# A change to a kernel

A Trainium2 kernel in raw Bass. Each change is traced through the code before it is run; then its result is given, and at the end why.

## The inputs

From the reference program:

~~~python
D_MODEL = 1024
BATCH = 1
SEQ = 256
DEPTH = 2
HEAD_DIM = 64
A_Q_HEADS = 8
A_KV_HEADS = 2
A_GROUP = A_Q_HEADS // A_KV_HEADS
WINDOW = 128
BLOCK = 128
ROPE_THETA = 500000.0
ROPE_DIM = HEAD_DIM // 4
A_WIDTH = A_Q_HEADS * HEAD_DIM
KV_WIDTH = A_KV_HEADS * HEAD_DIM
B_GROUPS = 8
B_GROUP_DIM = 64
B_WIDTH = B_GROUPS * B_GROUP_DIM
CHUNK = 128
EVEN_IN_WIDTH = A_WIDTH + 2 * KV_WIDTH + 2 * B_WIDTH
EVEN_MIX_WIDTH = A_WIDTH + B_WIDTH
POOL_WINDOWS = (2, 4, 8, 16)
POOL_GROUPS = len(POOL_WINDOWS)
POOL_WIDTH = D_MODEL
POOL_GROUP_DIM = POOL_WIDTH // POOL_GROUPS
MEM_LEN = 256
X_HEADS = 4
X_HEAD_DIM = D_MODEL // X_HEADS
N_EXPERTS = 16
N_EXPERT_GROUPS = 4
EXPERTS_PER_GROUP = N_EXPERTS // N_EXPERT_GROUPS
TOP_K = 2
D_EXPERT = D_MODEL // 2
ALPHA = (2.0 * DEPTH) ** 0.25
BETA = (8.0 * DEPTH) ** -0.25
LN_EPS = 1e-5
GRID_W = 64
CTX_LEN = 256
N_MIXERS = 3
Q_BLOCK = 128
ROPE_BASE = 10000.0
NORM_EPS = 1e-6
DIFF_DH = 64
DIFF_HEADS = D_MODEL // (2 * DIFF_DH)
def setup_inputs(seed=0):
    out = dict(first_inputs(seed))
    for name, value in second_inputs(seed + 1).items():
        if name != "x":
            out[name + "_2"] = value
    return out
def setup_inputs(seed=0):
    import zlib
    import numpy as np
    out = dict(_drawn_inputs(seed))
    spreads = {}
    factors = {'l0_sinks': 8.0,
     'l0_sgu_ln_b': 5.392,
     'ada_b_2': 3.25,
     'norm1_g_2': 8.0,
     'norm2_g_2': 6.848,
     'diff_q_norm_2': 8.0,
     'diff_k_norm_2': 8.0,
     'diff_lambda_q1_2': 64.0,
     'diff_lambda_k1_2': 64.0,
     'diff_lambda_q2_2': 8.0,
     'diff_lambda_k2_2': 8.0,
     'diff_subln_2': 8.0,
     'gqa_q_norm_2': 8.0,
     'gqa_k_norm_2': 8.0}
    for name, (base, spread) in spreads.items():
        noise = np.random.default_rng([zlib.crc32(name.encode()), seed]).standard_normal(out[name].shape)
        drawn = base * np.exp(spread * noise) if base else spread * noise
        out[name] = jnp.asarray(drawn.astype(out[name].dtype))
    for name, factor in factors.items():
        out[name] = (out[name] * factor).astype(out[name].dtype)
    return out
~~~

## The kernel

This version passes the check below. Parts that the changes do not touch are left out, as marked.

~~~python
from contextlib import ExitStack
import math
import numpy as np
import concourse.bass as bass
from concourse import mybir
F32 = mybir.dt.float32
F32R = mybir.dt.float32r
I32 = mybir.dt.int32
ACT = mybir.ActivationFunctionType
ALU = mybir.AluOpType
AXX = mybir.AxisListType.X
P = 128
TOK = 256
NT = TOK // P
D = 1024
KC = D // P
# ... lines 17 to 19 left out
F_EXPERT, N_EXP = 512, 16
# ... lines 21 to 61 left out
def landed(s):
    kinds = [kind for kind, _ in SEQUENCE[s % RAW:s + 1:RAW]]
# ... lines 64 to 76 left out
class Count:
# ... lines 78 to 82 left out
    def get(self, name):
        return self.n.get(name, 0)
    def add(self, name, k=1):
        self.n[name] = self.get(name) + k
    def at(self, name, offset=0):
        value = self.get(name) + offset
        return value if self.i is None else self.i * self.stride[name] + value
    def enter(self, i):
        self.i, self.entered = i, dict(self.n)
    def lo(self, n):
        return n + 1 if self.i is None else self.i * LOOP_TILES + n + 1
# ... lines 94 to 102 left out
def build(nc, A, out):
    ctx = ExitStack()
    with ctx:
# ... lines 106 to 117 left out
        X = sb("X", [P, NT, D])
# ... lines 119 to 128 left out
        PB = sb("PB", [P, 4, 512])
        PT = sb("PT", [P, 2, 4, TOK])
        PRM = sb("PRM", [P, 2, D])
        TAB = sb("TAB", [P, 512])
# ... lines 133 to 139 left out
        rw_hi = sb("rw_hi", [P, KC, N_EXP], F32R)
# ... lines 141 to 163 left out
        PS = ctx.enter_context(nc.psum_tensor("PS", [P, 8, 512], F32))
# ... lines 165 to 169 left out
        wb_full, wb_freed = sem("wb_full"), sem("wb_freed")
        y_freed = sem("y_freed")
# ... lines 172 to 185 left out
        prm_used = sem("prm_used")
        ada_used = sem("ada_used")
        mod_ready = sem("mod_ready")
        fill_freed = sem("fill_freed")
        head_copied, head_summed, head_root = sem("head_copied"), sem("head_summed"), sem("head_root")
        mod_out, mod_in = sem("mod_out"), sem("mod_in")
        input_landed, bias_landed = sem("input_landed"), sem("bias_landed")
        route_ready = sem("route_ready")
        moe_landed = [sem(f"moe_landed{i}") for i in range(MOE_RING)]
        expert_sems = ["used",
                       "made", "x_full", "x_ready",
                       "map_full", "map_ready",
                       "silu_done", "h_ready",
                       "ht_full", "ht_ready",
                       "o_hi", "o_ready",
                       "y_full"]
        gs = [{name: sem(f"l{layer}_{name}") for name in expert_sems} for layer in range(2)]
        result_ready = sem("result_ready")
        out_done = sem("out_done")
        PBf = PB[:, :, :].rearrange("p a b -> p (a b)")
        KTf = KT[:, :, :].rearrange("p a b -> p (a b)")
        Vf = V[:, :, :].rearrange("p a b -> p (a b)")
        PTf = PT[:, :, :, :].rearrange("p a b c -> p (a b c)")
        PRMf = PRM[:, :, :].rearrange("p a b -> p (a b)")
        rtf = rt[:, :, :, :].rearrange("p a b c -> p (a b c)")
        mod_sums = [PTf[:, 1024 * layer + 512:1024 * layer + 1024] for layer in range(2)]
        mod_staged = [QT[0:96, 0, layer * P:(layer + 1) * P] for layer in range(2)]
        mod_bank = PS[:, 7, :]
        QTf = QT[:, :, :].rearrange("p a b -> p (a b)")
# ... lines 215 to 220 stand in the diff
        XC = HC
        head_squares = [PB[:, j, :] for j in range(2)]
        head_rows = [PB[:, 2 + j, :] for j in range(2)]
        head_rstd = [PTf[:, j * 512:(j + 1) * 512] for j in range(2)]
        head_terms = [PTf[:, (2 + j) * 512:(3 + j) * 512] for j in range(2)]
        def q_column(kind, i, g):
            t, at = (i // 8, 2 * (i % 8) + g) if kind == "diff" else (i % 2, i // 2)
            return q_scale[:, t, at:at + 1]
        def q_bank(k_tiles):
            return head_bank(k_tiles, 0)
        def head_bank(j, what):
            return PS[:, 2 * (j % 2) + what, :]
        silu_buf = PBf[:, 0:512].rearrange("p (s t) -> p s t", s=2)
        he_buf = PBf[:, 512:1024].rearrange("p (s t) -> p s t", s=2)
        Hf = H[:, :, :].rearrange("p a b -> p (a b)")
        moe_extra = [Hf[:, 0:TILE], Hf[:, TILE:2 * TILE], Vf[:, 0:TILE], Vf[:, TILE:2 * TILE]]
        xe = [KTf[:, j * D:(j + 1) * D].rearrange("p (k s) -> p k s", s=P) for j in range(2)]
        hid_t = KTf[:, 2048:2560].rearrange("p (j s) -> p j s", s=P)
        onehot = PBf[:, 0:256].rearrange("p (t e s) -> p t e s", t=NT, e=2)
        onehot_t = PBf[:, 0:256].rearrange("p (t s) -> p t s", t=NT)
        hid_silu = PBf[:, 512:1024]
        hid = PBf[:, 1024:1536]
        slot_map = at_lo[:, 2:4, :]
        o_parts = [at_hi[:, 4 * j:4 * j + 4, :].rearrange("p a b -> p (a b)") for j in range(2)]
        Xk = X[:, :, :].rearrange("p t (c q i) -> p t c i q", c=4, i=2)
        all_xt = PTf.rearrange("p (k s) -> p k s", s=TOK)
        all_silu = QT[:, :, :].rearrange("p a b -> p (a b)")
        all_h = KTf[:, 0:2048]
        all_ht = KTf[:, 2048:4096].rearrange("p (e j s) -> p e j s", e=2, j=4)
# ... lines 250 to 304 left out
        for _, n, rows in mod_parts:
            loads.append((mod_sums[0][rows, :], bias[0, n]))
# ... lines 307 to 309 left out
        def _(sp):
            c = Count()
            def slot_wait(s):
# ... lines 313 to 315 left out
                elif s >= RAW:
# ... lines 317 to 320 left out
            def mods_until(end):
                while c.get("ada") < end:
# ... lines 323 to 325 left out
                    rows = ada[layer].rearrange("(i r) (g w) -> i (r g) w", r=32, g=4)
                    sp.dma_start(raw[:, s % RAW, 0:MOD_COLS], rows[i]).then_inc(raw_landed[s % RAW], 16)
                    c.add("ada")
            def load(pieces):
# ... lines 330 to 333 left out
                for dst, src in pieces(raw[:, slot, :]):
                    sp.dma_start(dst, src).then_inc(raw_landed[slot], 16)
# ... lines 336 to 349 left out
            def gated(gate, up, down, n_f, late):
# ... lines 351 to 374 left out
                if late is not None:
# ... lines 376 to 384 left out
            def moe(layer):
# ... lines 386 to 389 left out
                def load_expert(rows):
# ... lines 391 to 394 left out
                    elif MOE_RAW <= slot < MOE_EXTRA:
                        slot_wait(order_of(dense) + at - MOE_RAW)
                    elif MOE_EXTRA <= slot < 12:
# ... lines 398 to 401 left out
                    for j in range(2):
                        sp.dma_start(t[:, j * D:(j + 1) * D], rows[j]).then_inc(moe_landed[slot], 16)
# ... lines 404 to 435 left out
            sp.dma_start(X[:, :, :], A["x"][0].rearrange("(t p) d -> p t d", p=P)).then_inc(input_landed, 16)
            gemm(A["l0_w_in"], 0, D)
            for dst, src in loads[N_COLIN:]:
                sp.dma_start(dst, src, allow_slow_non_contiguous=True).then_inc(setup_landed, 16)
            for layer in range(2):
# ... lines 441 to 444 left out
                else:
                    cols512(A["l1_w_in"], 0)
                    modulation_columns(0)
                    sp.dma_start(HL, A["ctx_2"][0].rearrange("(t p) d -> p t d", p=P)).then_inc(x_landed, 16)
                    cols512(A["l1_w_in"], 512)
                    for _, n, rows in mod_parts:
                        sp.dma_start(mod_sums[1][rows, :], bias[1, n]).then_inc(bias_landed, 16)
# ... lines 452 to 481 left out
            sp.dma_start(out[0].rearrange("(t p) d -> p t d", p=P), X[:, :, :]).then_inc(out_done, 16)
# ... lines 483 to 485 left out
        def _(pool):
# ... lines 487 to 496 left out
            def lo_until(end, head=0):
                for _ in range(head):
                    lo()
                loops = (end - c.get("tile")) // LOOP_TILES
                with pool.Fori(0, loops) as i:
                    c.enter(i)
                    for _ in range(LOOP_TILES):
                        lo()
                    c.leave(loops)
                while c.get("tile") < end:
# ... lines 507 to 509 left out
        def _(pe):
            c = Count()
            def mods(end):
                if 0 == c.get("ada") < end:
                    pe.wait_ge(wb_freed, 7)
                while c.get("ada") < end:
# ... lines 516 to 520 left out
                                        raw[:, s % RAW, n * 512:(n + 1) * 512], start=a % MOD_TILES == 0, stop=a % MOD_TILES == MOD_TILES - 1)
                    ins.then_inc(ada_used, 1)
                    c.add("ada")
            def tile_wait():
                if c.get("tile") < MOE_AT[1]:
                    mods(ADA_USED[c.get("tile")])
                pe.wait_ge(lo_done, c.lo(c.get("tile")))
                slot = c.get("tile") % RING
                return w_hi[:, slot, :], w_lo[:, slot, :]
            def tile_end(ins):
                ins.then_inc(tile_used, 1)
                c.add("tile")
            def wb_wait():
                if c.get("wb") >= 3:
                    pe.wait_ge(wb_freed, c.at("wb", -2 if c.get("wb") < WB_FIRST else -3))
                bank = PS[:, wb_bank(c.get("wb")), :]
                c.add("wb")
                return bank
            def y_wait(pairs=1):
                if c.get("y") + pairs > 2:
                    pe.wait_ge(y_freed, c.get("y") + pairs - 2)
                at = c.get("y")
                c.add("y", pairs)
                return at % 2
            def parts(dst, s_hi, s_lo, m_hi, m_lo, first, last):
                pe.matmul(dst, s_hi, m_hi, start=first, stop=False)
                pe.matmul(dst, s_hi, m_lo, start=False, stop=False)
                return pe.matmul(dst, s_lo, m_hi, start=False, stop=last)
            def at_wait():
                pe.wait_ge(wb_freed, c.at("wb"))
# ... lines 551 to 565 stand in the diff
                x_hi, x_lo = ats[at]
                for group in range(groups):
                    pair = y_wait()
                    tiles = width * KC // TILE
                    for h in range(tiles):
                        hi, lo = tile_wait()
                        nk = KC // tiles
                        rows_apart = by_rows and group == groups - 1 and h == tiles - 1
                        order = [(kk, t) for t in range(NT) for kk in range(nk)] if rows_apart else \
                            [(kk, t) for kk in range(nk) for t in range(NT)]
                        for kk, t in order:
                            k = h * nk + kk
                            ins = parts(PS[:, 2 * pair + t, 0:width],
                                        x_hi[:, k, t * P:(t + 1) * P], x_lo[:, k, t * P:(t + 1) * P],
                                        hi[:, kk * width:(kk + 1) * width], lo[:, kk * width:(kk + 1) * width],
                                        k == 0, k == KC - 1)
                            if rows_apart and (kk, t) == (nk - 1, 0):
                                ins.then_inc(rows_full, 1)
                        tile_end(ins)
            def gemm_t(tiles, at=0, own_bank=None):
                x_hi, x_lo = ats[at]
                for _ in range(tiles):
                    bank = wb_wait() if own_bank is None else own_bank
                    hi, lo = tile_wait()
                    for m in range(2):
                        for k in range(KC):
                            w0 = k * 256 + m * P
                            ins = parts(bank[:, m * TOK:(m + 1) * TOK], hi[:, w0:w0 + P], lo[:, w0:w0 + P],
                                        x_hi[:, k, :], x_lo[:, k, :], k == 0, k == KC - 1)
                    tile_end(ins)
            def heads_t(k_tiles, q_tiles, wide, turned, at=0, odd=0):
                freed, free = c.get("wb"), c.get("y")
                def sums(j):
                    c.add("head")
                    if j == 0:
                        pe.wait_ge(y_freed, free)
# ... lines 602 to 623 left out
            def tables(wide):
                transpose_src()
                bank = wb_wait()
                for j in range(4):
                    src = TAB[:, j % 2 * 256 + j // 2 * P:j % 2 * 256 + j // 2 * P + P] if wide else PB[:, 0, j * P:(j + 1) * P]
                    ins = pe.transpose(bank[:, j * P:(j + 1) * P], src, ident[:, :])
                ins.then_inc(wb_full, 1)
                c.add("wb", 1 - wide)
            def gemm_late(groups):
                for _ in range(groups):
# ... lines 634 to 642 left out
            def gated(n_f, at=0, between=None, late=None, last=None, by_rows=False):
# ... lines 644 to 654 left out
                def dn(first, end):
# ... lines 656 to 662 left out
                    rows_apart = by_rows and end
                    for j, t in [(j, t) for t in range(NT) for j in range(2)] if rows_apart else \
# ... lines 665 to 667 left out
                        for n in range(2):
                            at = j * D + n * 512
                            ins = parts(PS[:, 2 * ((pair + n) % 2) + t, :], s_hi, s_lo, hi[:, at:at + 512],
                                        lo[:, at:at + 512], first and j == 0, end and j == 1)
# ... lines 672 to 682 left out
                if between is not None:
                    to_at(between, wait=False)
                with pe.Fori(0, loops) as i:
                    c.enter(i)
                    for _ in range(4):
                        step()
                    c.leave(loops)
                if late is not None:
                    gemm_late(late)
                for _ in range(1 + 4 * loops, steps):
                    step()
                if last is not None:
                    to_at(last, wait=False)
                dn(False, True)
            def attention(n, s_groups, scores, n_chunks, pv, fill=None, queries_last=False):
                pe.wait_ge(y_freed, c.get("y"))
# ... lines 699 to 711 left out
                def prob(i, _):
                    return PB[:, i % 4, :] if s_groups == 1 else PB[:, 2 * (i % 2), :]
                base = c.get("t")
                for it in range(n + 3):
# ... lines 716 to 726 left out
                    if fill is not None:
# ... lines 728 to 741 left out
            to_at(X)
# ... lines 743 to 750 left out
                pe.wait_ge(mod_in, 32 * (layer + 1))
                bank = wb_wait()
                pe.transpose(bank[:, 0:96], mod_staged[layer], ident[0:96, 0:96]).then_inc(wb_full, 1)
                c.add("wb", layer)
            def head_gains():
                bank = wb_wait()
                pe.transpose(bank[:, 0:G_COLS], gain_in[:, :], ident[0:G_COLS, 0:G_COLS]).then_inc(wb_full, 1)
                at_wait()
                bank = wb_wait()
                for wide in range(2):
                    ins = pe.matmul(bank[:, 2 * wide:2 * wide + 2], swap[wide][:, :], gains[:, 0, 2 * wide:2 * wide + 2],
                                    start=True, stop=True)
                ins.then_inc(wb_full, 1)
            def diff_attention(path):
                nk = TOK * (1 + path)
                def scores(i, m, bank):
                    t, h = divmod(i, 8)
                    r = slice(64 * m, 64 * m + 64)
                    return pe.matmul(bank[:, 0:nk], QT[r, h, t * P:(t + 1) * P], KT[r, h, 0:nk], start=True, stop=True)
                state = {}
                def pv(i):
                    h = i % 8
                    if h % 4 == 0:
                        state["bank"] = o_bank()
                    for kc in range(nk // P):
                        ins = pe.matmul(state["bank"][:, (h % 4) * P:(h % 4 + 1) * P], PT[:, i % 2, kc, 0:P],
                                        V[:, kc, h * P:(h + 1) * P], start=kc == 0, stop=kc == nk // P - 1)
                    if h % 4 == 3:
                        ins.then_inc(o_full, 1)
                attention(16, 2, scores, lambda i: nk // P, pv, queries_last=True)
# ... lines 781 to 788 stand in the diff
                at_wait()
                gemm(1)
                to_at(HC, wait=False)
                gemm(1)
                at_wait()
                gemm(1, at=1)
# ... lines 795 to 801 stand in the diff
                gated(F_FFN // P, between=V[:, 2:4, :], by_rows=True)
                heads_t(1, 0, 1, False, at=1, odd=1)
                gemm(1, 256, at=1)
            def cross(layer):
                if layer == 1:
                    to_at(H, wait=False)
                    mods(45)
                    at_wait()
                    gemm_t(4)
                gemm(2)
                mods((20, 52)[layer])
                to_at(X, wait=False)
                mods((21, 53)[layer])
                at_wait()
                gemm_t(4)
                def scores(i, _, bank):
                    h, t = divmod(i, 2)
                    for j in range(2):
                        ins = pe.matmul(bank[:, 0:TOK], QT[:, 2 * h + j, t * P:(t + 1) * P], KT[:, 2 * h + j, 0:TOK],
                                        start=j == 0, stop=j == 1)
                    return ins
                def pv(i):
                    h, t = divmod(i, 2)
                    if t == 0:
                        return
                    bank = o_bank()
                    for dc in range(2):
                        for kc in range(2):
                            at = h * 256 + dc * P
                            ins = pe.matmul(bank[:, dc * TOK:(dc + 1) * TOK], V[:, kc, at:at + P], PT[:, h % 2, kc, :],
                                            start=kc == 0, stop=kc == 1)
                    ins.then_inc(o_full, 1)
                attention(8, 1, scores, lambda i: 2, pv, lambda it: mods((23, 54)[layer] + min((it + 1) // 2, 4)))
                pe.wait_ge(y_freed, c.get("y"))
# ... lines 836 to 842 stand in the diff
                for k in range(KC):
                    ins = parts(bank[0:N_EXP, 0:TOK], rw_hi[:, k, :], rw_lo[:, k, :], at_hi[:, k, :], at_lo[:, k, :],
                                k == 0, k == KC - 1)
                ins.then_inc(wb_full, 1)
                transpose_src()
                bank = wb_wait()
                for t in range(NT):
# ... lines 850 to 855 stand in the diff
                for at, pairs in enumerate((((upto, 0),), ((ones, 0), (upto, 1)), ((ones, 0), (ones, 1)))):
                    for j, (w, t) in enumerate(pairs):
# ... lines 858 to 863 stand in the diff
                pe.wait_ge(wb_freed, c.get("wb"))
                pe.wait_ge(mod_ready, 3 * (layer + 1))
                if layer == 1:
                    assert c.get("wb") == WB_FIRST, c.get("wb")
                with pe.If(most <= SLOTS):
                    experts_gathered(layer, pair)
                with pe.Else():
                    experts_all(layer, pair)
            def expert_tiles(layer, at):
                tiles = []
                for m in (at, at + 1):
                    slot = m % MOE_RING
                    in_layer = len(range(slot, MOE_TILES, MOE_RING))
                    pe.wait_ge(moe_landed[slot], 32 * (layer * in_layer + m // MOE_RING + 1))
                    tiles.append(moe_slot(m, layer))
                return tiles
            def experts_gathered(layer, pair):
                g = gs[layer]
                def y_bank(n, t):
                    return PS[:, 2 * ((pair + n) % 2) + t, :]
                def gather(p):
                    pe.wait_ge(g["made"], p + 1)
                    if p >= 2:
                        pe.wait_ge(g["o_ready"], p - 1)
                    for k in range(KC):
                        for t in range(NT):
                            ins = pe.matmul(PS[:, 6 + k // 4, (k % 4) * P:(k % 4 + 1) * P], Xk[:, t, k // 2, k % 2, :],
                                            onehot_t[:, t, :], start=t == 0, stop=t == NT - 1)
                    ins.then_inc(g["x_full"], 1)
# ... lines 893 to 1016 left out
            for layer in range(2):
                if layer == 0:
# ... lines 1019 to 1031 left out
                    def scores(i, _, bank):
# ... lines 1033 to 1038 left out
                    def pv(i):
                        t, h = divmod(i, 8)
                        if h == 0:
                            state["bank"] = PS[:, 0, :]
                            if t:
                                pe.wait_ge(y_freed, c.get("y"))
# ... lines 1045 to 1059 left out
                    to_at(mem_rows, wait=False)
# ... lines 1061 to 1063 left out
                    pe.wait_ge(y_freed, c.get("y"))
# ... lines 1065 to 1079 left out
                else:
                    mods(34)
                    to_at(X, wait=False)
# ... lines 1083 to 1085 left out
                    gemm(1)
                    mods(36)
                    to_at(HL, wait=False)
                    gemm(1)
                    transpose_src()
                    pe.wait_ge(tab_landed, 16 * 6)
                    for j2 in range(4):
                        bank = wb_wait()
                        for j in (2 * j2, 2 * j2 + 1):
                            for s in range(NT):
                                ins = pe.matmul(bank[:, (j % 2) * TOK:(j % 2 + 1) * TOK], H[:, s, j * P:(j + 1) * P],
                                                BAND[:, s, j2, :], start=s == 0, stop=s == NT - 1)
                        ins.then_inc(wb_full, 1)
                    mods(38)
                    at_wait()
                    hi, lo = tile_wait()
                    for g in range(4):
                        bank = wb_wait()
                        for m in range(2):
                            for cc in range(2):
                                at = (2 * g + cc) * 256 + m * P
                                ins = parts(bank[:, m * TOK:(m + 1) * TOK], hi[:, at:at + P], lo[:, at:at + P],
                                            at_hi[:, 2 * g + cc, :], at_lo[:, 2 * g + cc, :], cc == 0, cc == 1)
                        if g < 3:
                            ins.then_inc(wb_full, 1)
                    tile_end(ins)
                    mods(40)
                    at_wait()
                gemm(2, at=1 - layer)
# ... lines 1115 to 1121 stand in the diff
            def scores(i, _, bank):
                h, t = divmod(i, 2)
                return pe.matmul(bank, QT[:, h, t * P:(t + 1) * P], KT[:, h // 4, :], start=True, stop=True)
            state = {}
            def pv(i):
                h, t = divmod(i, 2)
                if t == 0:
                    return
                if h % 2 == 0:
                    state["bank"] = o_bank()
                for kc in range(4):
                    ins = pe.matmul(state["bank"][:, (h % 2) * TOK:(h % 2 + 1) * TOK],
                                    V[:, kc, (h // 4) * P:(h // 4 + 1) * P], PT[:, h % 2, kc, :],
                                    start=kc == 0, stop=kc == 3)
                if h % 2 == 1:
                    ins.then_inc(o_full, 1)
# ... lines 1138 to 1144 stand in the diff
            c = Count()
            c.n["limit"] = MOE_AT[0]
            def split():
                n = c.get("split")
                i = c.i
                s = order_of(n)
                use = landed(s)
                act.wait_ge(raw_landed[s % RAW], use if i is None else i * (32 * LOOP_TILES // RAW) + use)
                if n >= RING:
                    used = n - RING + 1
                    act.wait_ge(tile_used, used if i is None else i * LOOP_TILES + used)
                for layer in range(2):
                    if i is None and 0 <= n - MOE_AT[layer] < RING:
                        act.wait_ge(gs[layer]["used"], MOE_TILES - 8)
                nc.scalar.activation(w_hi[:, n % RING, :], raw[:, s % RAW, :], ACT.Copy).then_inc(hi_done, 1)
                c.add("split")
            def ahead(more=RING):
                while c.get("split") < min(c.get("tile") + more, c.get("limit")):
                    split()
            def tiles(n):
                for _ in range(n):
                    c.add("tile")
                    ahead()
            def full():
                ahead()
                c.add("full")
                act.wait_ge(wb_full, c.get("full"))
            def bank():
                b = PS[:, wb_bank(c.get("wb")), :]
                c.add("wb")
                return b
            def prm():
# ... lines 1177 to 1180 left out
                for j, src in prm_loads[n]:
                    if isinstance(src, tuple):
                        for m, s in enumerate(src):
                            act.dma_start(PRM[:, 0, m * 512:(m + 1) * 512], rowb(s)).then_inc(prm_landed, 16)
                    else:
                        act.dma_start(PRM[:, j, :], src).then_inc(prm_landed, 16)
# ... lines 1187 to 1194 left out
            def hi_of(dst, src):
                nc.scalar.activation(dst, src, ACT.Copy).then_inc(hi_evac, 1)
            def to_at(affine=None, at=0):
                for t in range(NT):
                    for h in range(2):
                        dst = ats[at][0][:, 4 * h:4 * h + 4, t * P:(t + 1) * P]
                        if affine is not None and h:
                            full()
                            b = bank().rearrange("p (k t) -> p k t", k=4)
                            tmp = PBf[:, (2 * t + 1) * 512:(2 * t + 2) * 512].rearrange("p (k t) -> p k t", k=4)
                            for k in range(4):
                                ins = nc.scalar.activation(tmp[:, k, :], b[:, k, :], ACT.Identity, scale=affA[:, 4 + k:5 + k],
                                                           bias=affine[:, 4 + k:5 + k])
                            ins.then_inc(act_step, 1)
                            c.add("own")
                            act.wait_ge(act_step, 1 + c.get("own"))
                            hi_of(dst, tmp)
                        elif affine is not None:
                            ahead()
                            bank()
                            c.add("full")
                            c.add("aff")
                            act.wait_ge(aff_ready, c.get("aff"))
                            hi_of(dst, PBf[:, 2 * t * 512:(2 * t + 1) * 512].rearrange("p (k t) -> p k t", k=4))
                        else:
                            full()
                            hi_of(dst, bank().rearrange("p (k t) -> p k t", k=4))
# ... lines 1222 to 1224 left out
            def gated(n_f, between=None, late=None, last=None):
# ... lines 1226 to 1243 left out
                if between is not None:
                    between()
                with act.Fori(0, loops) as i:
                    c.enter(i)
                    before = c.get("split")
                    for _ in range(4):
# ... lines 1250 to 1253 left out
                if late is not None:
                    late()
                for _ in range(1 + 4 * loops, steps):
                    step()
                if last is not None:
# ... lines 1259 to 1261 left out
            def attention(n, s_groups, nk, kind, scale, o_at=None, evac=None, chunks=None, fill=None):
                def e(i):
# ... lines 1264 to 1267 left out
                    for g in range(s_groups):
# ... lines 1269 to 1275 left out
                        else:
                            ins = nc.scalar.activation(p, b[:, 0:w], ACT.Exp, bias=s[:, 0:1], accum_out=s[:, 1:2],
                                                       scale=scale if scale is not None else q_column(kind, i, g))
# ... lines 1279 to 1291 left out
                for it in range(n + 3):
# ... lines 1293 to 1302 left out
                    if fill is not None:
# ... lines 1304 to 1344 left out
            def rms(rows=X):
                for t in range(NT):
                    stat()
                    nc.scalar.activation(PTf[:, 0:D], rows[:, t, :], ACT.Square, accum_out=ms[:, t:t + 1]).then_inc(act_step, 1)
# ... lines 1349 to 1352 left out
            for dst, src in loads[:N_COLIN]:
                act.dma_start(dst, src, allow_slow_non_contiguous=True).then_inc(colin_landed, 16)
# ... lines 1355 to 1364 left out
            def mod_to_dram(layer):
                act.wait_ge(mod_ready, 3 * (layer + 1))
                for cnd, n, rows in mod_parts:
                    act.dma_start(mods_grid[cnd, layer, n], mod_sums[layer][rows, :]).then_inc(mod_out, 16)
# ... lines 1369 to 1455 left out
            for layer in range(2):
                if layer == 0:
# ... lines 1458 to 1466 left out
                    hi_of(rw_hi[:, :, :], rw[:, :, :])
# ... lines 1468 to 1492 left out
                else:
# ... lines 1494 to 1496 left out
                    rms(HL)
# ... lines 1498 to 1573 left out
        def _(dve):
# ... lines 1575 to 1582 left out
            def y_done(ins):
                ins.then_inc(y_freed, 1)
                c.add("y")
                dve.wait_ge(y_freed, c.get("y"))
# ... lines 1587 to 1596 left out
            def lo_of(dst, src, hi):
                return dve.tensor_tensor(dst, src, hi.bitcast(F32), ALU.subtract)
# ... lines 1599 to 1605 left out
            def ready(ins):
                ins.then_inc(src_ready, 1)
                c.add("src")
                dve.wait_ge(src_ready, c.get("src"))
# ... lines 1610 to 1614 left out
            def to_at(A8=None, B8=None, at=0):
                quarters = [(t, h) for t in range(NT) for h in range(2)]
                freed_before = c.get("wb")
                banks = []
                def scale(j):
                    h = quarters[j][1]
                    tmp = PBf[:, j * 512:(j + 1) * 512].rearrange("p (k t) -> p k t", k=4)
                    if A8 is not None and h == 1:
                        c.add("full")
                        bank()
                        banks.append(tmp)
                        return
                    full()
                    banks.append(bank().rearrange("p (k t) -> p k t", k=4))
                    if A8 is not None:
                        for i in range(4):
                            k = 4 * h + i
                            ins = dve.tensor_scalar(tmp[:, i, :], banks[j][:, i, :], A8[:, k:k + 1], B8[:, k:k + 1],
                                                    ALU.mult, ALU.add)
                        ins.then_inc(aff_ready, 1)
                        c.add("aff")
                        banks[j] = tmp
                def lo(j):
                    t, h = quarters[j]
                    sl = (slice(None), slice(4 * h, 4 * h + 4), slice(t * P, (t + 1) * P))
                    hi_wait()
                    lo_of(ats[at][1][sl], banks[j], ats[at][0][sl]).then_inc(wb_freed, 1)
                    dve.wait_ge(wb_freed, freed_before + j + 1)
                for j in range(len(quarters) + 1):
                    if j < len(quarters):
                        scale(j)
                    if j:
                        lo(j - 1)
            def prm_wait():
                n = c.get("prm")
                need = sum(sum(len(s) if isinstance(s, tuple) else 1 for _, s in prm_loads[j]) for j in range(n + 1))
                dve.wait_ge(prm_landed, 16 * need)
                c.add("prm")
            def rows_apart():
                c.add("rows")
                dve.wait_ge(rows_full, c.get("rows"))
            def residual_norm(per_pair, signal=True, between=None, banks_first=False, by_rows=False):
                first = c.get("y")
                def add(p, t):
                    x = X[:, t, p * 512:(p + 1) * 512]
# ... lines 1660 to 1664 left out
                def stats(p, t):
                    D1(dve.bn_stats(bn[:, t, p, :], X[:, t, p * 512:(p + 1) * 512]))
                def centre(t):
# ... lines 1668 to 1670 left out
                    D1(dve.scalar_tensor_tensor(X[:, t, :], X[:, t, :], hs[:, t, 0:1], PRM[:, 0, :], ALU.subtract, ALU.mult))
                def scale(t):
                    done()
                    D1(dve.reciprocal(mv[:, t, 1:2], mv[:, t, 0:1]))
                    (ready if signal else D1)(dve.scalar_tensor_tensor(X[:, t, :], X[:, t, :], mv[:, t, 1:2], PRM[:, 1, :],
# ... lines 1676 to 1693 left out
                if between is not None:
# ... lines 1695 to 1702 left out
                if between is None:
# ... lines 1704 to 1714 left out
            def residual_late():
                prm_wait()
                for p in range(2):
                    tiles(2)
                    part = slice(p * 512, (p + 1) * 512)
                    for t in range(NT):
                        gated_rows = QTf[:, (2 * p + t) * 512:(2 * p + t + 1) * 512]
                        freed(dve.tensor_tensor(gated_rows, bank(), PRM[:, 0, part], ALU.mult))
                        ins = dve.tensor_tensor(X[:, t, part], X[:, t, part], gated_rows, ALU.add)
# ... lines 1724 to 1728 left out
            def residual_gate(per_pair, to_rms=True, rows=X, scratch=PBf, by_rows=False):
# ... lines 1730 to 1733 left out
                for j in range(len(order) + 1):
                    if j < len(order):
# ... lines 1736 to 1738 left out
                        elif by_rows and per_pair and p == t == 1:
                            tiles(per_pair)
                        elif by_rows and not per_pair and t == 1 and p == 0:
                            c.add("tile")
                            dve.wait_ge(tile_used, c.get("tile"))
                        elif per_pair and p not in seen:
# ... lines 1745 to 1748 left out
                        if j == last_of_pair[p]:
                            ins.then_inc(y_freed, 1)
                            c.add("y")
                            gated_by[j] = (y_freed, c.get("y"))
# ... lines 1753 to 1756 left out
                    if j:
                        p, t = order[j - 1]
                        dve.wait_ge(*gated_by[j - 1])
                        x = rows[:, t, p * 512:(p + 1) * 512]
# ... lines 1761 to 1769 left out
            def rms_to_h(asked=False, rows=HL, src=X):
                if not asked:
                    for _ in range(NT):
                        ask(dve.tensor_copy(hs[:, 0, 0:1], hs[:, 0, 0:1]))
                for t in range(NT):
                    done()
                    D1(dve.reciprocal(mv[:, 0, 1:2], ms[:, 2 + t:3 + t]))
                    ready(dve.tensor_scalar(rows[:, t, :], src[:, t, :], mv[:, 0, 1:2], None, ALU.mult))
# ... lines 1778 to 1783 left out
            def y_to(dsts, width=512, per=2):
                pair = c.get("y")
                tiles(per)
                for t in range(NT):
                    ins = dve.tensor_copy(dsts[t], ybank(pair, t)[:, 0:width])
                    if t == NT - 1:
                        ins.then_inc(y_freed, 1)
# ... lines 1791 to 1794 left out
            def settled():
                dve.wait_ge(dve_step, c.get("step"))
                dve.wait_ge(stat_ready, c.get("ask"))
                dve.wait_ge(y_freed, c.get("y"))
            def head_norm(n, dh, at, gain, signal=False, first=0, nt=NT):
# ... lines 1800 to 1807 left out
                D1(dve.tensor_tensor(v, v, stats[2].unsqueeze(3).to_broadcast([P, nt, n, dh]), ALU.mult))
                for t in range(nt):
                    g = bc[:, gain:gain + dh].unsqueeze(1).to_broadcast([P, n, dh])
                    (ready if signal else D1)(dve.tensor_tensor(v[:, t, :, :], v[:, t, :, :], g, ALU.mult))
            def heads_t(k_dsts, q_dsts, gain, wide, turned):
                first, freed_before = c.get("head"), c.get("wb")
                for j, dst in enumerate(k_dsts + q_dsts):
# ... lines 1815 to 1825 left out
                    if turned:
                        terms = [term.rearrange("p (b t) -> p b t", b=2) for term in head_terms]
                        for part, src in ((0, b), (1, head_bank(j, 1).rearrange("p (b t) -> p b t", b=2))):
                            D1(dve.scalar_tensor_tensor(terms[part], src, gains[:, part, own:own + 1],
                                                        TAB[:, part * TOK:(part + 1) * TOK].unsqueeze(1).to_broadcast([P, 2, TOK]),
# ... lines 1831 to 1836 left out
                    elif j < len(k_dsts):
# ... lines 1838 to 1849 left out
            def tables(wide):
                if wide:
                    ready(dve.tensor_copy(hs[:, 0, 0:1], hs[:, 0, 0:1]))
                else:
                    for cs in range(2):
                        src = TAB[:, 0:256].rearrange("p (t c d) -> p t c d", t=NT, c=2)[:, :, cs, :]
                        (ready if cs else D1)(dve.tensor_copy(PB[:, 0, cs * 256:(cs + 1) * 256].rearrange("p (t m d) -> p t m d", t=NT, m=2),
                                                              src.unsqueeze(2).to_broadcast([P, NT, 2, 64])))
# ... lines 1858 to 1867 left out
            def gated(n_f, between=None, late=None, last=None, by_rows=False):
# ... lines 1869 to 1887 left out
                if between is not None:
                    between()
                with dve.Fori(0, loops) as i:
                    c.enter(i)
                    for _ in range(4):
                        step()
                    c.leave(loops)
                if late is not None:
                    late()
                for _ in range(1 + 4 * loops, steps):
                    step()
                if last is not None:
# ... lines 1900 to 1903 left out
            def attention(n, s_groups, nk, kind, scale, o_at, o_evac):
# ... lines 1905 to 1917 left out
                def m(i):
# ... lines 1919 to 1922 left out
                    for g in range(s_groups):
# ... lines 1924 to 1936 left out
                        else:
                            D1(dve.tensor_reduce(s[:, 3:4], b[:, 0:w], AXX, ALU.max))
                            ins = dve.tensor_scalar(s[:, 0:1], s[:, 3:4], scale if scale is not None else q_column(kind, i, g),
# ... lines 1940 to 1974 left out
            def o_split(dst_hi, dst_lo, k, own_bank=None):
                b = (ybank(c.get("y"), 0) if own_bank is None else own_bank).rearrange("p (k q) -> p k q", k=k)
# ... lines 1977 to 1983 left out
            D1(dve.tensor_copy(select[0:32, 0:P].rearrange("p (r g) -> p r g", g=4),
                               ident[0:32, 0:32].unsqueeze(2).to_broadcast([32, 32, 4])))
# ... lines 1986 to 1989 left out
            for _ in range(NT):
                ready(dve.tensor_copy(hs[:, 0, 0:1], hs[:, 0, 0:1]))
            to_at()
            for wide in range(2):
                quarter = (16, 32)[wide]
                dst = swap[wide][:, :].rearrange("p (a b q) -> p a b q", b=2, q=quarter)
                src = ident[:, :].rearrange("p (a b q) -> p a b q", b=2, q=quarter)
                for b in range(2):
                    D1(dve.tensor_copy(dst[:, :, b, :], src[:, :, 1 - b, :]))
# ... lines 1999 to 2003 left out
            def spread():
# ... lines 2005 to 2008 left out
                rep_c = bank()[:, 0:64].rearrange("p (c i) -> p i c", c=2).unsqueeze(3).to_broadcast([P, MOD_TILES, 2, 4])
                own_g = select[:, P:P + 4].unsqueeze(1).unsqueeze(1).to_broadcast([P, MOD_TILES, 2, 4])
# ... lines 2011 to 2034 left out
            def mod_sum(layer):
# ... lines 2036 to 2038 left out
                for n in range(3):
                    rows = slice(32 * n, 32 * n + 8)
                    dve.tensor_tensor(mod_sums[layer][rows, :], mod_sums[layer][rows, :], mod_bank[rows, :], ALU.add)\
                        .then_inc(mod_ready, 1)
            def diff_attention(path):
                nk = TOK * (1 + path)
                def o_evac(i):
# ... lines 2046 to 2050 left out
                    y_done(dve.tensor_tensor((HC, HL)[path][:, t, (h // 4) * 512:(h // 4 + 1) * 512].rearrange("p (h d) -> p h d", h=4),
                                             ybank(c.get("y"), 0).rearrange("p (h d) -> p h d", h=4),
                                             head_weights[:, own].unsqueeze(2).to_broadcast([P, 4, P]), ALU.mult))
                attention(16, 2, lambda i: nk, "diff", None, lambda i: i % 4 == 3, o_evac)
                dve.wait_ge(y_freed, c.get("y"))
                for t in range(NT):
                    head_norm(8, P, D * (1 - path), B_SUB, signal=True, first=t, nt=1)
            def context_and_latents():
# ... lines 2059 to 2079 left out
                residual_gate(2, rows=XC)
                a, b8 = affine_of(1, 0, 1)
                rms_to_h(asked=True, rows=HL, src=XC)
# ... lines 2083 to 2091 left out
                residual_gate(0, rows=XC, scratch=QTf)
                a, b8 = affine_of(1, 1, 0)
                rms_to_h(asked=True, rows=V[:, 2:4, :], src=XC)
# ... lines 2095 to 2102 left out
            def cross(layer):
                if layer == 1:
                    dve.wait_ge(x_landed, 48)
                    for _ in range(NT):
# ... lines 2107 to 2124 left out
            def rank_of(v, rank):
                g = v.shape[1]
                larger, equal = (PBf[:, j * 256:j * 256 + g * 16].rearrange("p (g j i) -> p g j i", j=4, i=4) for j in range(2))
                other, this = v.unsqueeze(2).to_broadcast([P, g, 4, 4]), v.unsqueeze(3).to_broadcast([P, g, 4, 4])
                before = bc[:, B_BEFORE:B_BEFORE + 16].rearrange("p (j i) -> p j i", j=4).unsqueeze(1).to_broadcast([P, g, 4, 4])
# ... lines 2130 to 2134 left out
            def router(layer):
# ... lines 2136 to 2145 left out
                freed(dve.tensor_tensor(R(1), b, small(0).to_broadcast([P, NT, N_EXP]), ALU.subtract))
# ... lines 2147 to 2151 left out
                D1(dve.tensor_tensor(R(1), R(1), small(0, 1).to_broadcast([P, NT, N_EXP]), ALU.mult))
                D1(dve.tensor_tensor(R(2), R(1), bc[:, B_RBIAS:B_RBIAS + N_EXP].unsqueeze(1).to_broadcast([P, NT, N_EXP]), ALU.add))
# ... lines 2154 to 2163 left out
                D1(dve.tensor_tensor(rank.rearrange("p (t g) e -> p t g e", t=NT), rank.rearrange("p (t g) e -> p t g e", t=NT),
                                     grank.unsqueeze(3).to_broadcast([P, NT, 4, 4]), ALU.mult))
# ... lines 2166 to 2168 left out
                ready(dve.tensor_tensor(R(11), R(4), small(0, 1).to_broadcast([P, NT, N_EXP]), ALU.mult))
# ... lines 2170 to 2177 left out
            def experts_gathered(layer):
                g = gs[layer]
                def made(p):
                    shape = [P, NT, 2, SLOTS]
                    dve.tensor_tensor(onehot, TAB[:, T_IOTA:T_IOTA + SLOTS].unsqueeze(1).unsqueeze(1).to_broadcast(shape),
                                      rt[:, 9, :, 2 * p:2 * p + 2].unsqueeze(3).to_broadcast(shape), ALU.is_equal)\
# ... lines 2184 to 2243 left out
            for layer in range(2):
                if layer == 1:
# ... lines 2246 to 2249 left out
                    rms_to_h(rows=HL, src=HL)
                    lambda_column()
                    to_at(a, b8, 1)
                if layer == 0:
# ... lines 2254 to 2270 left out
                    for g2 in range(2):
                        full()
                        freed(dve.tensor_tensor(WT[:, 4 * g2:4 * g2 + 4, :], bank().rearrange("p (g t) -> p g t", g=4),
                                          TAB[:, 256:384].unsqueeze(1).to_broadcast([P, 4, P]), ALU.mult))
                    hi_wait()
                    D1(lo_of(rw_lo[:, :, :], rw[:, :, :], rw_hi[:, :, :]))
                    for t in range(NT):
                        v = H[:, t, 0:640].rearrange("p (h d) -> p h d", h=10)
                        cos = trig[:, 2, t, :].unsqueeze(1).to_broadcast([P, 10, 8])
                        sin = trig[:, 3, t, :].unsqueeze(1).to_broadcast([P, 10, 8])
# ... lines 2281 to 2300 left out
                    for _ in range(NT):
# ... lines 2302 to 2311 left out
                    for t in range(NT):
# ... lines 2313 to 2316 left out
                        D1(dve.tensor_tensor(v, v, hs[:, 0, 0:8].unsqueeze(2).to_broadcast([P, 8, 64]), ALU.subtract))
# ... lines 2318 to 2322 left out
                        D1(dve.tensor_tensor(v, v, hs[:, 2, 0:8].unsqueeze(2).to_broadcast([P, 8, 64]), ALU.mult))
# ... lines 2324 to 2326 left out
                    for t in range(NT):
# ... lines 2328 to 2330 left out
                        freed(dve.tensor_tensor(sq, b, col[:, C_SGUB:C_SGUB + 8].unsqueeze(2).to_broadcast([P, 8, 64]), ALU.add))
# ... lines 2332 to 2431 left out
~~~

## The check

Each version is built for the chip and then run in the instruction-level simulator with its race detector on. The run must end, and the outputs must be finite and agree with the reference within bounds. A version can fail by a data race, a semaphore race, a deadlock, NaN or inf, wrong values, a read of memory that it has not written, or a refusal by the build. The simulator fills memory that was never written with NaN and refuses most reads of bytes that still belong to an earlier tile.

## Change 1, to the kernel above

~~~diff
--- before.py
+++ after.py
@@ -215,6 +215,8 @@
         ats = [(at_hi, at_lo), (at2_hi, at2_lo)]
         sgu_raw = KTf[:, 2048:3072].rearrange("p (g s) -> p g s", g=8)
         fill_bank = PS[:, 2, :]
+        rehearsed = rw_hi[:, :, :].rearrange("p k e -> p (k e)")
+        rehearsed_4 = rehearsed.unsqueeze(1).to_broadcast([P, 4, P])
         WT = QTf[:, 1024:2048].rearrange("p (g t) -> p g t", g=8)
         mem_rows = V[:, 2:4, :]
         HL, HC = H[:, :, 0:D], H[:, :, D:2 * D]
@@ -551,15 +553,24 @@
             def transpose_src(n=1):
                 c.add("src", n)
                 pe.wait_ge(src_ready, c.get("src"))
-            def to_at(src, wait=True):
+            def rehearse(n):
+                if c.get("y") > 1:
+                    pe.wait_ge(y_freed, c.get("y") - 1)
+                for _ in range(n):
+                    pe.matmul(PS[:, 2 * (c.get("y") % 2), :].rearrange("p (a b) -> p a b", b=P), rehearsed, rehearsed_4,
+                              start=True, stop=True)
+            def to_at(src, wait=True, idle={}):
                 for t in range(NT):
+                    rehearse(idle.get((t, "rows"), 0))
                     transpose_src()
                     for h in range(2):
+                        rehearse(idle.get((t, h), 0))
                         bank = wb_wait()
                         for j in range(4):
                             k = 4 * h + j
                             ins = pe.transpose(bank[:, j * P:(j + 1) * P], src[:, t, k * P:(k + 1) * P], ident[:, :])
                         ins.then_inc(wb_full, 1)
+                rehearse(idle.get("end", 0))
                 if wait:
                     at_wait()
             def gemm(groups, width=512, at=0, by_rows=False):
@@ -781,8 +792,9 @@
             def context_and_latents():
                 gemm(2, at=1)
                 heads_t(4, 0, 0, False, at=1)
-                to_at(HL, wait=False)
+                to_at(HL, wait=False, idle={(1, 0): 9, (1, 1): 9, "end": 5})
                 columns(1)
+                rehearse(6)
                 heads_t(0, 4, 0, False, at=1)
                 diff_attention(0)
                 pe.wait_ge(y_freed, c.get("y"))
@@ -795,7 +807,7 @@
                 tables(0)
                 gemm(1, at=1)
                 heads_t(4, 4, 0, True)
-                to_at(HL, wait=False)
+                to_at(HL, wait=False, idle={(1, 1): 6, "end": 11})
                 diff_attention(1)
                 gated(F_FFN // P, at=1, between=HL, late=2, last=HL)
                 at_wait()
@@ -836,7 +848,7 @@
                 gemm(2, by_rows=True)
             def moe(layer):
                 mods(MOD_TILES * layer + 31)
-                to_at(X, wait=False)
+                to_at(X, wait=False, idle={(1, "rows"): 9, (1, 1): 5})
                 mods(MOD_TILES * (layer + 1))
                 at_wait()
                 bank = wb_wait()
@@ -850,6 +862,7 @@
                     ins = pe.transpose(bank[:, t * N_EXP:(t + 1) * N_EXP], PBf[0:N_EXP, t * P:(t + 1) * P],
                                        ident[0:N_EXP, 0:N_EXP])
                 ins.then_inc(wb_full, 1)
+                rehearse(25)
                 transpose_src()
                 bank = wb_wait()
                 upto, ones = TAB[:, 256:384], TAB[:, 383:384].to_broadcast([P, P])
@@ -858,6 +871,7 @@
                         ins = pe.matmul(bank[:, at * N_EXP:(at + 1) * N_EXP], w, rt[:, 3, t, :], start=j == 0,
                                         stop=j == len(pairs) - 1)
                 ins.then_inc(wb_full, 1)
+                rehearse(7)
                 pe.wait_ge(route_ready, layer + 1)
                 most = pe.value_load(route[0:1, 0:1], min_val=0, max_val=TOK)
                 pair = y_wait(2)
@@ -1115,7 +1129,7 @@
                 cross(layer)
                 moe(layer)
             context_and_latents()
-            to_at(HL)
+            to_at(HL, idle={"end": 30})
             gemm(1, 256)
             tables(1)
             heads_t(1, 4, 1, True)
@@ -1138,7 +1152,7 @@
             attention(16, 1, scores, lambda i: 4, pv, queries_last=True)
             pe.wait_ge(y_freed, c.get("y"))
             gemm(2, by_rows=True)
-            to_at(HL)
+            to_at(HL, idle={(0, "rows"): 22, "end": 20})
             gated(F_FFN // P, by_rows=True)
         @block.scalar
         def _(act):
~~~

### Trace

1. Hunks in order.
 - `rehearsed` views `rw_hi` (F32R, KC*16 = 128 columns) and `rehearsed_4` broadcasts it to [P, 4, 128].
 - `rehearse(n)` issues n matmuls into `PS[:, 2 * (c.get("y") % 2), :]`, bank 0 or 2, after a wait on `y_freed`. `to_at` gains `idle` hooks before the row wait, before each `wb_wait`, and at the end.
 - `context_and_latents`: hooks (1,0):9, (1,1):9, end:5; `rehearse(6)`; later (1,1):6, end:11.
 - `moe`: hooks (1,"rows"):9, (1,1):5; `rehearse(25)`; `rehearse(7)`.
 - Tail: end:30, then (0,"rows"):22 and end:20.

2. Operand legality. The stationary operand is [P,128], the moving operand 4*128 = 512 columns, and the output 512 fp32, exactly one 2 KiB bank. Both inputs are in SBUF with the same dtype. The zero step is in a later free dimension, so dim 0 still steps partitions. No refusal is visible.

3. Are the `rw_hi` bytes written before the first read? The first `rehearse` is in `moe(0)`. ACT writes them in layer 0 by `hi_of(rw_hi[:, :, :], rw[:, :, :])`. DVE then does `hi_wait()` and the `rw_lo` subtraction, and later raises `wb_freed` and `src_ready`, on which PE waits many times before `moe`. The order is transitive. No later printed line rewrites `rw_hi`.

4. Is the target free of its y user? With y = 2 the wait is `y_freed >= 1`, so pair 0 is free and bank 0 is written. With y = 3 it is 2, so pair 1 is free and bank 2 is written. With y = 10 it is 9, so pair 8 (banks 0 and 1) is free. This equals `y_wait()`, which for one pair waits for y + 1 - 2. The following gemm writes the same bank from PE with `start` true on its first k, and matmuls complete in program order. Against y pairs the rule holds; only waits on `y_freed` are added, no increments.

5. Banks 0 to 3 have other users that y does not count: `head_bank(j, what)` is `PS[:, 2 * (j % 2) + what, :]`, and `q_bank(k_tiles)` is `head_bank(k_tiles, 0)`. `heads_t` starts its sums after `pe.wait_ge(y_freed, free)`, and its printed counts are "head" and "wb". So `rehearse` has no wait of its own on the readers of head banks. The cover must come from `wb_wait` or `transpose_src`.

6. Parity of y. The call `heads_t(1, 0, 1, False, at=1, odd=1)` is followed directly by `gemm(1, 256, at=1)`. Taking `odd` as an offset on the head index, the one head uses bank 2, which points to an even y there. Going backward, each `gated` appears to take 2 pairs, `diff_attention` 4 and the gemms 4, so y looks even at both `to_at(HL)` calls and `rehearse` writes bank 0. The bodies are partly left out, so this is an inference.

7. First `to_at(HL)`, after `heads_t(4, 0, 0, False, at=1)`. Let its wb banks be w0 to w0+3, one per tile through `gemm_t`. Past `WB_FIRST` the wait is wb - 3. Quarter (0,0) waits for `wb_freed` w0+1 and (0,1) for w0+2. The nine matmuls at (1,0) stand before the third `wb_wait`, so wb proves only heads 0 and 1 done. Head 2 uses `head_bank(2, 0)` = bank 0, head 3 uses bank 2. Either parity therefore lands on a head not proved finished by wb.

8. Does `transpose_src` close it? It would if DVE raised `src_ready` for HL row 1 after finishing the heads. Those DVE lines (2059 to 2079) are left out. The printed waits do not prove it.

9. Second `to_at(HL)`, after `heads_t(4, 4, 0, True)`. PE starts those sums only after all y pairs are freed, and the pairs of the two `gemm(1, at=1)` calls are freed by DVE `residual_gate(2, rows=XC)`. The next printed lines are `a, b8 = ...` and `rms_to_h(asked=True, rows=HL, src=XC)`, which raise `src_ready` twice. The DVE `heads_t` therefore comes after both, so here `src_ready` does not order the head reads at all.

10. Only wb is left at that place. Heads take w0 to w0+7. At (1,1) the last passed wait is for quarter (1,0), wb = w0+10, so freed is at least w0+7: heads 0 to 6. Head 7's turned rows are on bank 3, so bank 0 looks clear of ordinary heads. But `q_bank(4)` is `head_bank(4, 0)`, bank 0. By its name and `q_column`, it gathers the sums of all four q tiles, head 7 included, for `q_scale`. Its reader would then come after the sums of head 7, while freed w0+7 proves only head 6. The reading line is left out. Before the change, the output banks were written only after probabilities that need `q_scale`, which would order that read.

11. Consequence if unordered: PE writes bank 0 while ACT or DVE reads it. The Trainium skill's PSUM page says two engines on one bank and quadrant at once collide, reads included, and that the guard belongs on bank by quadrant. A race detector would report the pair.

12. `moe`. Rehearsals follow `gemm(2, by_rows=True)`; the `y_freed` wait covers pair y-2. The mods accumulate in bank 7, the router uses wb banks, and `rehearse(7)` precedes `y_wait(2)`. No conflict appears.

13. Tail. After the 256-wide gemm y is odd, so end:30 goes to bank 2, where the one odd head stood. Its wb w0 is proved freed by (1,1), wb = w0+4, so freed is at least w0+1. `rehearse` at (0,"rows"):22 follows a gemm pair and is covered by `y_freed`.

14. Weighing. Legality, initial data and y pairs close. At least two places in `context_and_latents` rest on `y_freed` alone while head banks or the q bank may still be read. The first is (1,0) of the first `to_at(HL)`; the second is (1,1) of the second, where `src_ready` provably gives no cover. Unseen lines could still supply an order, so the forecast is a PSUM data race, with a pass as the main alternative.

Verdict before the run: it fails with a data race (chance of passing: 42 in 100).

### Result

The version failed with a data race.

~~~text
PsumBankConflict: PSUM bank conflict (core 0): PE WRITE(PS) and the earlier Activation READ(PS) both use PSUM bank 0, partitions 0-31, and nothing orders them: the earlier instruction is Activation instruction #370 and engine PE is only synchronized with Activation instructions through #369.
Prior Instruction I-15290 : ACT Activation wait:S[wb_freed]>=111 out=[dt.float32@PT_set:[[2048, 128], [1, 512]]] in=[dt.float32@PS_set:[[4096, 128], [1, 512]], dt.float32@ms_set+4:[[6, 128], [1, 1]], 0.015625, 0] func=ActivationFunctionType.Sqrt  update:S[head_root]++1
Current Instruction I-9172 :  PE Matmult wait:S[y_freed]>=33 out=[dt.float32@PS_set:[[4096, 128], [1, 512]]] in=[dt.float32r@rw_hi_set:[[128, 128], [0, 4], [1, 128]], dt.float32r@rw_hi_set:[[128, 128], [1, 128]]] start_tensor_calc=True stop_tensor_calc=True tile_size=(128, 128) tile_position=(0, 0) 
~~~

## Trying a fix

Step 7 found it: `y_freed`>=33 makes y 34, so (1,0) writes bank 0; the `Sqrt` raising `head_root` with factor 0.015625 is likely head 2's. An unused bank is needed; `+ 1` avoids unturned heads here and step 10's `q_bank`.

~~~diff
--- before.py
+++ after.py
@@ -558,5 +558,5 @@
                     pe.wait_ge(y_freed, c.get("y") - 1)
                 for _ in range(n):
-                    pe.matmul(PS[:, 2 * (c.get("y") % 2), :].rearrange("p (a b) -> p a b", b=P), rehearsed, rehearsed_4,
+                    pe.matmul(PS[:, 2 * (c.get("y") % 2) + 1, :].rearrange("p (a b) -> p a b", b=P), rehearsed, rehearsed_4,
                               start=True, stop=True)
             def to_at(src, wait=True, idle={}):
~~~

Banks 1 and 3 belong to the same y pairs, so the wait still covers them. Unturned heads likely use only `what` 0. In the turned call, `wb_freed` at (1,1) covers heads 0 to 6, hence bank 1, while `q_bank(4)` is bank 0. No count or space changes. The risk is a left-out reader of bank 1 or 3; the printed uses make a pass likely. Chance of passing: 83 in 100.

The patched version deadlocked.

~~~text
DeadlockException: Deadlock detected!
simulate(): machine quiescent with 13 timeline(s) still parked — deadlock:
  Core 0: PE waits for DVE, DVE waits for PE.
  The program has branches, so an instruction said to be still to come may never run.
  Core 0: PE is stuck at I-10830 (EventSemaphore, just before kernel.py:571): y_freed (Sem109) is 46 and must be >= 47. DVE I-19126 (TensorTensor, kernel.py:1761) would add 1, but comes 106 instructions after I-18931, where DVE is stuck; 13 more instructions would add to it.
  Core 0: DVE is stuck at I-18931 (EventSemaphore, just before kernel.py:1612): wb_full (Sem107) is 175 and must be >= 176. PE I-10835 (Matmult, kernel.py
~~~

### A second try, on top of the first

The bank conflict no longer shows, and the run gets further; a second fault now shows. PE needs `y_freed` 47 and has 46. From y = 34, `diff_attention(0)` adds 4, four gemms 4 and `diff_attention(1)` 4, giving 46; the following `gated` likely takes 2, so y is 48. Its `to_at(between, wait=False)` and `to_at(last, wait=False)` pass no `idle`, yet `rehearse(0)` still waits for y - 1 = 47. That pair can be freed only after `dn(False, True)`, which follows on PE. DVE meanwhile needs `wb_full` 176 and has 175, likely from the transposes behind PE's wait; the message is cut there. A rehearsal of no matmuls must not wait. One guard in `rehearse` mends every empty hook, in all `to_at` calls.

~~~diff
--- before.py
+++ after.py
@@ -555,5 +555,5 @@
                 pe.wait_ge(src_ready, c.get("src"))
             def rehearse(n):
-                if c.get("y") > 1:
+                if n and c.get("y") > 1:
                     pe.wait_ge(y_freed, c.get("y") - 1)
                 for _ in range(n):
~~~

With `n` zero, `rehearse` issues nothing, so the transposes in `gated` run as before the change and DVE gets its `wb_full`. Hooks that do rehearse keep their wait, and their y pairs are complete on PE. No kernel wait is lost. The remaining risk lies in the tail rehearsals, not yet reached: y is likely 51, then 57, so bank 3, whose earlier pair the wait covers. A pass is likely. Chance of passing: 88 in 100.

The patched version passed the check.

The pass confirms both one-line patches: `+ 1` removes the conflict, and `if n and` removes the deadlock. The patched version was not run on a chip. The patches cure both faults and keep every hook and matmul count. That `gated` takes two pairs, that unturned heads use only `what` 0, and that `wb_freed` covers the readers of bank 1 in the turned call were guesses at left-out lines. The second try miscounts the tail: from y = 51, `gemm(1, 256)` adds 1, the four output banks of the attention 4 and `gemm(2, by_rows=True)` 2, so y is then 58, not 57, and the last rehearsals write bank 1, not bank 3. The wait covers the earlier pair there too.

## Why change 1 failed

The deciding rule, in the message and on the Trainium skill's PSUM page, is that accesses by two engines to one bank and quadrant must be ordered. Before the change, `to_at` wrote no bank chosen by `y`.

The second rule is that a wait on output pairs may count only pairs whose release needs nothing later on the waiting engine. Before the change, `to_at` had no such wait.

A chip is exposed too: the page reports an error and wrong reads for such a collision, and the matmul would overwrite sums not yet read.

The trace in hindsight. The forecast of a PSUM race was right, and step 7 decided it. If the call is the one at (1, 0), the message settles step 8's doubt, since `src_ready` gave no order there; it also shows an even y, as step 6 inferred.

The trace missed the deadlock. Step 3 puts the first `rehearse` in `moe(0)`, which holds only for those that issue matmuls; calls with `n` of 0 start at the first `to_at(X)`. Step 4 compares the wait with `y_wait()` and notes only that waits are added, but a `to_at` inside `gated` can run when y already counts pairs that PE has still to fill. So the y pairs do not close, as step 14 says they do.

Steps 6, 8, 9 and 10 rest on left-out lines; step 9's pairing of `residual_gate(2, rows=XC)` with the two gemms is a guess, so "provably" in step 14 is too strong. The second suspected race, on the q bank, is neither shown nor refuted by the runs: the patched version writes bank 1 there.

To carry over. When filler matmuls write a PSUM bank chosen by one counter, list every other name for that bank and check, at each insertion point, that a wait already passed covers the last access to it by another engine. Check also, at every call that a new wait reaches, those with an empty hook included, that its release needs nothing later on the waiting engine.
